# A change to a kernel

A Trainium2 kernel in Tile for eight cores. Each change is traced through the code before it is run; then its result is given, and at the end why.

## The reference

~~~python
import jax, jax.numpy as jnp
from jax import lax
import numpy as np
D_MODEL = 2048
BATCH = 1
SEQ = 256
DEPTH = 2
CHUNK = 64
EPS = 1e-6
A_BLOCK = 128
A_GROUPS = 4
A_WIDTH = D_MODEL // 2
A_GROUP_DIM = A_WIDTH // A_GROUPS
B_WINDOWS = (2, 4, 8, 16)
B_GROUPS = len(B_WINDOWS)
B_WIDTH = D_MODEL // 2
B_GROUP_DIM = B_WIDTH // B_GROUPS
EVEN_IN = 2 * A_WIDTH + B_WIDTH
EVEN_MIX = A_WIDTH + B_WIDTH
C_HEADS = 16
C_HEAD_DIM = 128
C_WIDTH = C_HEADS * C_HEAD_DIM
Q_BLOCK = 128
ODD_IN = 3 * C_WIDTH + C_HEADS
D_FF = 5632
CONV_WIDTH = 3
N_EVEN = (DEPTH + 1) // 2
N_ODD = DEPTH // 2
kernel_name = 'hybrid_gmlp_pool_fox_encoder'
def rms_norm(x, g):
    x32 = x.astype(jnp.float32)
    y = x32 * lax.rsqrt(jnp.mean(x32 * x32, axis=-1, keepdims=True) + EPS)
    return (y * g.astype(jnp.float32)).astype(x.dtype)
def group_layer_norm(v, g, b):
    v32 = v.astype(jnp.float32)
    mu = jnp.mean(v32, axis=-1, keepdims=True)
    var = jnp.mean(jnp.square(v32 - mu), axis=-1, keepdims=True)
    y = (v32 - mu) * lax.rsqrt(var + EPS) * g.astype(jnp.float32) + b.astype(jnp.float32)
    return y.astype(v.dtype)
def block_causal_mask(n):
    c = jnp.arange(n) // CHUNK
    return c[:, None] >= c[None, :]
def spatial_gating(z, ln_g, ln_b, w_s, b_s):
    bsz, s, _ = z.shape
    u = z[..., :A_WIDTH]
    v = z[..., A_WIDTH:].reshape(bsz, s, A_GROUPS, A_GROUP_DIM)
    v = group_layer_norm(v, ln_g, ln_b)
    v = v.reshape(bsz, s // A_BLOCK, A_BLOCK, A_GROUPS, A_GROUP_DIM)
    w = jnp.where(block_causal_mask(A_BLOCK)[None], w_s, jnp.zeros((), w_s.dtype))
    gate = jnp.einsum('gts,bnsgd->bntgd', w, v) + b_s.T[None, None, :, :, None]
    return u * gate.reshape(bsz, s, A_WIDTH)
def multiscale_pool(p, w_pool, scale):
    bsz, s, _ = p.shape
    p = p.reshape(bsz, s, B_GROUPS, B_GROUP_DIM)
    pos = jnp.arange(s)
    outs = []
    for j, w in enumerate(B_WINDOWS):
        xg = p[:, :, j, :]
        x32 = xg.astype(jnp.float32)
        cs = jnp.cumsum(x32, axis=1)
        lagged = jnp.pad(cs, ((0, 0), (w, 0), (0, 0)))[:, :s]
        count = jnp.minimum(pos + 1, w).astype(jnp.float32)[None, :, None]
        d = ((cs - lagged) / count - x32).astype(p.dtype)
        outs.append(d @ w_pool[j])
    return jnp.concatenate(outs, axis=-1) * scale
def forgetting_attention(q, k, v, log_f):
    bsz, s, h, dh = q.shape
    c = jnp.cumsum(log_f, axis=1).transpose(0, 2, 1)
    scale = dh ** -0.5
    outs = []
    for i in range(s // Q_BLOCK):
        q0 = i * Q_BLOCK
        kl = q0 + Q_BLOCK
        logits = jnp.einsum('bqhd,bkhd->bhqk', q[:, q0:kl], k[:, :kl]).astype(jnp.float32) * scale
        logits = logits + c[:, :, q0:kl, None] - c[:, :, None, :kl]
        causal = (q0 + jnp.arange(Q_BLOCK))[:, None] >= jnp.arange(kl)[None, :]
        logits = jnp.where(causal, logits, -jnp.inf)
        probs = jax.nn.softmax(logits, axis=-1).astype(v.dtype)
        outs.append(jnp.einsum('bhqk,bkhd->bqhd', probs, v[:, :kl]))
    return jnp.concatenate(outs, axis=1)
def conv_ffn(h, w_up, conv_w, conv_b, w_down):
    s = h.shape[1]
    up = h @ w_up
    padded = jnp.pad(up, ((0, 0), (CONV_WIDTH - 1, 0), (0, 0)))
    conv = conv_b
    for j in range(CONV_WIDTH):
        conv = conv + padded[:, j:j + s] * conv_w[j]
    gate, val = conv[..., :D_FF], conv[..., D_FF:]
    return (jax.nn.silu(gate) * val) @ w_down
def setup_float32(seed: int = 0) -> dict:
    key = jax.random.key(0)
    ks = jax.random.split(key, 20)
    f32 = jnp.float32
    def nrm(k, shape, scale):
        return jax.random.normal(k, shape, f32) * scale
    return {
        'x': nrm(ks[0], (BATCH, SEQ, D_MODEL), 1.0),
        'norm_mix_g': 1.0 + nrm(ks[1], (DEPTH, D_MODEL), 0.05),
        'norm_ffn_g': 1.0 + nrm(ks[2], (DEPTH, D_MODEL), 0.05),
        'final_norm_g': 1.0 + nrm(ks[3], (D_MODEL,), 0.05),
        'w_in_even': nrm(ks[4], (N_EVEN, D_MODEL, EVEN_IN), D_MODEL ** -0.5),
        'ln_v_g': 1.0 + nrm(ks[5], (N_EVEN, A_GROUPS, A_GROUP_DIM), 0.05),
        'ln_v_b': nrm(ks[6], (N_EVEN, A_GROUPS, A_GROUP_DIM), 0.02),
        'w_spatial': nrm(ks[7], (N_EVEN, A_GROUPS, A_BLOCK, A_BLOCK), A_BLOCK ** -0.5),
        'b_spatial': 1.0 + nrm(ks[8], (N_EVEN, A_GROUPS, A_BLOCK), 0.1),
        'w_pool': nrm(ks[9], (N_EVEN, B_GROUPS, B_GROUP_DIM, B_GROUP_DIM), B_GROUP_DIM ** -0.5),
        'pool_scale': 1.0 + nrm(ks[10], (N_EVEN, B_WIDTH), 0.1),
        'w_out_even': nrm(ks[11], (N_EVEN, EVEN_MIX, D_MODEL), EVEN_MIX ** -0.5),
        'w_in_odd': nrm(ks[12], (N_ODD, D_MODEL, ODD_IN), D_MODEL ** -0.5),
        'b_forget': jax.random.uniform(ks[13], (N_ODD, C_HEADS), f32, 1.0, 5.0),
        'w_out_odd': nrm(ks[14], (N_ODD, C_WIDTH, D_MODEL), C_WIDTH ** -0.5),
        'w_up': nrm(ks[15], (DEPTH, D_MODEL, 2 * D_FF), D_MODEL ** -0.5),
        'conv_w': nrm(ks[16], (DEPTH, CONV_WIDTH, 2 * D_FF), CONV_WIDTH ** -0.5),
        'conv_b': nrm(ks[17], (DEPTH, 2 * D_FF), 0.02),
        'w_down': nrm(ks[18], (DEPTH, D_FF, D_MODEL), D_FF ** -0.5),
    }
def reference_float32(x, norm_mix_g, norm_ffn_g, final_norm_g, w_in_even, ln_v_g, ln_v_b,
              w_spatial, b_spatial, w_pool, pool_scale, w_out_even, w_in_odd,
              b_forget, w_out_odd, w_up, conv_w, conv_b, w_down):
    bsz, s, _ = x.shape
    for i in range(DEPTH):
        h = rms_norm(x, norm_mix_g[i])
        if i % 2 == 0:
            e = i // 2
            p = h @ w_in_even[e]
            z = jax.nn.gelu(p[..., :2 * A_WIDTH], approximate=False)
            y_a = spatial_gating(z, ln_v_g[e], ln_v_b[e], w_spatial[e], b_spatial[e])
            y_b = multiscale_pool(p[..., 2 * A_WIDTH:], w_pool[e], pool_scale[e])
            mix = jnp.concatenate([y_a, y_b], axis=-1) @ w_out_even[e]
        else:
            o = i // 2
            p = h @ w_in_odd[o]
            q = p[..., :C_WIDTH].reshape(bsz, s, C_HEADS, C_HEAD_DIM)
            k = p[..., C_WIDTH:2 * C_WIDTH].reshape(bsz, s, C_HEADS, C_HEAD_DIM)
            v = p[..., 2 * C_WIDTH:3 * C_WIDTH].reshape(bsz, s, C_HEADS, C_HEAD_DIM)
            f_logit = (p[..., 3 * C_WIDTH:] + b_forget[o]).astype(jnp.float32)
            log_f = jax.nn.log_sigmoid(f_logit)
            att = forgetting_attention(q, k, v, log_f).reshape(bsz, s, C_WIDTH)
            mix = att @ w_out_odd[o]
        x = x + mix
        x = x + conv_ffn(rms_norm(x, norm_ffn_g[i]), w_up[i], conv_w[i], conv_b[i], w_down[i])
    return rms_norm(x, final_norm_g)
_drawn_inputs = setup_float32
def setup_float32(seed=0):
    import zlib
    import numpy as np
    out = dict(_drawn_inputs(seed))
    spreads = {}
    factors = {'ln_v_g': 3.074, 'ln_v_b': 7.312, 'conv_b': 3.409}
    for name, (base, spread) in spreads.items():
        noise = np.random.default_rng([zlib.crc32(name.encode()), seed]).standard_normal(out[name].shape)
        drawn = base * np.exp(spread * noise) if base else spread * noise
        out[name] = __import__('jax').numpy.asarray(drawn.astype(out[name].dtype))
    for name, factor in factors.items():
        out[name] = (out[name] * factor).astype(out[name].dtype)
    return out
def setup_inputs():
    return {k: jnp.asarray(v).astype(jnp.bfloat16) for k, v in setup_float32(0).items()}
def reference(**inputs):
    out = reference_float32(**{k: v.astype(jnp.float32) for k, v in inputs.items()})
    return jax.tree.map(lambda v: v.astype(jnp.bfloat16), out)
~~~

## The kernel

This version passes the check below.

~~~python
import numpy as np
import ml_dtypes
from concourse import mybir
import concourse.bass as bass
bf = mybir.dt.bfloat16
f32 = mybir.dt.float32
AF = mybir.ActivationFunctionType
ALU = mybir.AluOpType
AX = mybir.AxisListType
ET = mybir.EngineType
GROUPS = [list(range(8))]
D, KB, T = 2048, 16, 128
FF, FC = 5632, 704
EPS = 1e-6
WINDOWS = (2, 4, 8, 16)
def input_shard_spec():
    ab = ("core_a", "core_b")
    al = ("core_a", "core_b", "hbm")
    return {
        "w_spatial": (None, ab, None, None),
        "b_spatial": (None, ab, None),
        "ln_v_g": (None, ab, None),
        "ln_v_b": (None, ab, None),
        "w_pool": (None, ab, None, None),
        "pool_scale": (None, ab),
        "w_out_odd": (None, al, None),
        "w_down": (None, al, None),
    }
def _tables():
    b16 = ml_dtypes.bfloat16
    k = np.arange(128)
    ident = np.eye(128)
    neg_u = -(k[:, None] <= k[None, :]).astype(np.float64)
    neg_1 = -np.ones((128, 128))
    mask = np.where(k[None, :] > k[:, None], -1e30, 0.0)
    m32 = np.arange(32)
    sel = [((k[:, None] % 16 == m32[None, :] % 16) & (m32[None, :] // 16 == c)) for c in range(2)]
    oh = np.zeros((128, 4, 128))
    for n in range(4):
        for q in range(8):
            oh[n * 8 + q, n, k // 16 == q] = 1
    const = np.concatenate([neg_u, neg_1, mask], axis=1).astype(b16)
    sel = np.concatenate(sel, axis=1).astype(b16)
    oh = oh.reshape(128, 512)[0:32].astype(b16)
    tab = np.zeros((8, 128, 5, 128), b16)
    own = np.zeros((8, 128, 2, 32), b16)
    for core in range(8):
        for c in range(2):
            own[core, :, c] = (k[:, None] == core * 16 + m32[None, :] % 16) & (m32[None, :] // 16 == c)
        if core % 2 == 0:
            tab[core, :, 0] = ident
            continue
        w = WINDOWS[core // 2]
        s, t = k[:, None], k[None, :]
        cnt = np.minimum(k + 1, w)
        inside = ((s <= t) & (s > t - w)).astype(np.float64)
        b0 = inside / cnt - ident
        hi = b0.astype(b16)
        tab[core, :, 1] = hi
        tab[core, :, 2] = b0 - hi.astype(np.float64)
        tab[core, :, 3] = inside / w - ident
        tab[core, :, 4] = (s - 128 > t - w) / w
    tab = np.concatenate([own.reshape(8, 128, 64), tab.reshape(8, 128, 640)], axis=2)
    return ident.astype(b16), const, sel, oh, tab
def kernel(tc, ins, outs):
    from contextlib import ExitStack
    with ExitStack() as st:
        _body(tc, tc.nc, ins, outs[0], st)
def _sync_dep(tc, frm, to, why):
    tc.add_manual_dep(frm.ins, to.ins.name, mybir.DependencyInfo(mybir.DependencyClass.Sync, mybir.DependencyReason.DATA), reason=why)
class _Side:
    def __init__(self, gen):
        self.gen, self.ready, self.done, self.result, self.count = gen, 0.0, False, None, 0
    def upto(self, weave, count):
        while self.count < count:
            self.step(weave)
    def step(self, weave):
        self.count += 1
        try:
            cost, wait = next(self.gen)
            weave.t += cost
            self.ready = weave.t + wait
        except StopIteration as e:
            self.done, self.result = True, e.value
class _Weave:
    def __init__(self):
        self.t, self.sides, self.later, self.seq = 0.0, [], [], 0
    def start(self, gen):
        s = _Side(gen)
        s.step(self)
        self.sides.append(s)
        return s
    def at(self, delay, fn):
        self.seq += 1
        self.later.append((self.t + delay, self.seq, fn))
        self.later.sort(key=lambda e: e[:2])
    def _run_later(self, limit):
        while self.later and self.later[0][0] <= limit:
            self.later.pop(0)[2]()
    def flush(self):
        self._run_later(float("inf"))
    def tick(self, cost):
        self.t += cost
        while True:
            due = [s for s in self.sides if not s.done and s.ready <= self.t]
            s = min(due, key=lambda s: s.ready) if due else None
            self._run_later(min(self.t, s.ready) if s else self.t)
            if s is None:
                break
            s.step(self)
        self.sides = [s for s in self.sides if not s.done]
    def finish(self, side):
        while not side.done:
            s = min((s for s in self.sides if not s.done), key=lambda s: s.ready)
            self.t = max(self.t, s.ready)
            self._run_later(self.t)
            s.step(self)
        return side.result
def _body(tc, nc, ins, out, st):
    pid = nc.sync.partition_id()
    gpid = nc.gpsimd.partition_id()
    ident_np, const_np, sel_np, oh_np, tab_np = _tables()
    sel_d = nc.inline_tensor(sel_np, name="tab_sel")
    oh_d = nc.inline_tensor(oh_np, name="tab_oh")
    ident_d = nc.inline_tensor(ident_np, name="tab_ident")
    const_d = nc.inline_tensor(const_np, name="tab_const")
    tab_d = nc.inline_tensor(tab_np, name="tab_core")
    wp = st.enter_context(tc.sbuf_pool(name="weights", bufs=1))
    ap_ = st.enter_context(tc.sbuf_pool(name="acts", bufs=1))
    sc = st.enter_context(tc.sbuf_pool(name="scratch", bufs=2))
    ps_mm = st.enter_context(tc.psum_pool(name="ps_mm", bufs=5))
    ps_tr = st.enter_context(tc.psum_pool(name="ps_tr", bufs=2))
    ps_f = st.enter_context(tc.psum_pool(name="ps_f", bufs=1))
    wz = ap_.tile([128, 512], bf, name="wz")
    nc.vector.memset(wz[:], 0.0)
    wz1 = ap_.tile([1, 128], bf, name="wz1")
    nc.vector.memset(wz1[:], 1.0)
    def warm(n, spare=False):
        f = mm_tile() if spare else ps_f.tile([128, 512], f32, name="fold")
        for _ in range(n):
            nc.tensor.matmul(f[:], wz[:, 0:128], wz[:], start=True, stop=True)
    def mm_tile():
        return ps_mm.tile([128, 512], f32, name="mm")
    def tr_tile():
        return ps_tr.tile([128, 4, 128], bf, name="tr")
    x = ins["x"]
    W = _Weave()
    big = []
    limit = [4000]
    def load(dst, src, kb, after=None):
        i = nc.sync.dma_start(out=dst, in_=src)
        acc = 0
        for j, k in reversed(big):
            acc += k
            if acc >= limit[0]:
                _sync_dep(tc, i, j, "load window")
                break
        if gate[0] is not None:
            _sync_dep(tc, i, gate[0], "load gate")
        big.append((i, kb))
        return i
    gate = [None]
    xin = [sc.tile([128, D], bf, name=f"xin{n}", tag="psum_out") for n in range(2)]
    idt = ap_.tile([128, 128], bf, name="idt")
    ident = idt[:]
    g0row = ap_.tile([16, 128], bf, name="g0row")
    nc.sync.dma_start(out=idt[:], in_=ident_d[:, :])
    nc.scalar.dma_start(out=xin[0][:, 0:1024], in_=x[0, 0:128, 0:1024])
    nc.scalar.dma_start(out=xin[0][:, 1024:2048], in_=x[0, 0:128, 1024:2048])
    nc.scalar.dma_start(out=g0row[:], in_=ins["norm_mix_g"][0].rearrange("(k p) -> k p", p=128))
    nc.scalar.preload_act_table_set("gelu_and_others")
    wsr = ap_.tile([128, 128], bf, name="wsr")
    bsr = ap_.tile([128, 1], bf, name="bsr")
    brow = ap_.tile([1, 768], bf, name="brow")
    for i, r in enumerate((ins["ln_v_g"][0], ins["ln_v_b"][0], ins["pool_scale"][0:1])):
        nc.gpsimd.dma_start(out=brow[:, 256 * i:256 * i + 256], in_=r)
    craw = ap_.tile([8, 2, 704], bf, name="craw")
    for v in range(2):
        nc.gpsimd.dma_start(out=craw[0:6, v, :], in_=ins["conv_w"].rearrange("l j c -> j l c")[:, :, bass.ds(gpid * FC + v * FF, FC)])
        nc.gpsimd.dma_start(out=craw[6:8, v, :], in_=ins["conv_b"][:, bass.ds(gpid * FC + v * FF, FC)])
    grow = ap_.tile([32, 256], bf, name="grow")
    wie = ins["w_in_even"][0].rearrange("(k p) n -> p k n", p=128)
    bcast = ap_.tile([128, 768], bf, name="bcast")
    lng, lnb, pscr = (bcast[:, 256 * i:256 * i + 256] for i in range(3))
    win = {}
    for c, base in (("v", (pid // 2) * 256 + 1024), ("u", (pid // 2) * 256 + (pid % 2) * 2048)):
        win[c] = []
        for q in range(2):
            w = wp.tile([128, 8, 256], bf, name=f"win{c}{q}")
            load(w[:], wie[:, 8 * q:8 * q + 8, bass.ds(base, 256)], 512)
            win[c].append(w)
            if c == "u" and q == 0:
                load(wsr[:], ins["w_spatial"][0, 0], 32)
                with nc.allow_non_contiguous_dma(reason="128 biases"):
                    load(bsr[:], ins["b_spatial"][0].rearrange("o p -> p o"), 16)
    load(xin[1][:], x[0, 128:256, :], 512)
    tabs = ap_.tile([128, 704], bf, name="tab")
    tab = tabs[:, 64:704].rearrange("p (a b) -> p a b", b=128)
    mine = [tabs[:, 32 * c:32 * c + 32] for c in range(2)]
    tab_src = tab_d[bass.ds(pid, 1)].squeeze(0)
    load(tabs[:, 0:448], tab_src[:, 0:448], 112)
    wpl = ap_.tile([128, 2, 256], bf, name="wpl")
    load(wpl[:], ins["w_pool"][0, 0].rearrange("(c p) o -> p c o", p=128), 128)
    wo_e = [wp.tile([128, D], bf, name=f"woe{i}") for i in range(2)]
    for i in range(2):
        load(wo_e[i][:].rearrange("p (k f) -> p k f", k=2), ins["w_out_even"][0][bass.ds((pid // 2) * 256 + (pid % 2) * 1024, 256), i * 1024:i * 1024 + 1024].rearrange("(k p) f -> p k f", p=128), 512)
    load(tabs[:, 448:704], tab_src[:, 448:704], 64)
    selt = ap_.tile([128, 64], bf, name="selt")
    load(selt[:], sel_d[:, :], 32)
    sel = [selt[:, 0:32], selt[:, 32:64]]
    em = ap_.tile([128, 128], f32, name="em")
    oht = ap_.tile([32, 512], bf, name="oht")
    load(oht[:], oh_d[:, :], 16)
    nc.sync.dma_start(out=grow[0:16, :], in_=ins["norm_ffn_g"].rearrange("l (r f) -> (l r) f", f=256))
    nc.sync.dma_start(out=grow[16:24, :], in_=ins["norm_mix_g"][1].rearrange("(r f) -> r f", f=256))
    nc.sync.dma_start(out=grow[24:32, :], in_=ins["final_norm_g"].rearrange("(r f) -> r f", f=256))
    onehot = oht[:].rearrange("p (n m) -> p n m", n=4)
    ct = ap_.tile([128, const_np.shape[1]], bf, name="ct")
    neg_u1 = ct[:, 0:256]
    neg_u = ct[:, 0:128]
    cmask = ct[:, 256:384]
    bfr = ap_.tile([128, 2], bf, name="bfr")
    gn = ap_.tile([128, 4, 256], bf, name="gn")
    G_FFN0, G_FFN1, G_MIX1, G_FINAL = range(4)
    limit[0] = 880
    def load_up(l, ch, t):
        src = ins["w_up"][l].rearrange("(k p) n -> p k n", p=128)
        o, wd, nk = ((0, 256, 8), (256, 448, 4))[ch]
        t[ch] = [[], []]
        for v in range(2):
            for q in range(16 // nk):
                w = wp.tile([128, nk, wd], bf, name=f"up{ch}{v}_{q}")
                load(w[:], src[:, q * nk:q * nk + nk, bass.ds(pid * FC + v * FF + o, wd)], 128 * nk * wd * 2 // 1024)
                t[ch][v].append(w)
                yield
    def up_w(t, v, m, k, width=128):
        ch, o = (0, m * 128) if m < 2 else (1, (m - 2) * 128)
        nk = 8 if ch == 0 else 4
        return t[ch][v][k // nk][:, k % nk, o:o + width]
    def down_tile(l, i):
        alias = ["winv0", "winv1", "winu0", "winu1", "woe0", "woe1"]
        return wp.tile([128, D if i < 5 else D // 2], bf, name=f"dn{l}_{i}", tag=f"dn{i}" if l == 0 or i == 5 else alias[i])
    def load_down(l, tiles):
        for i in range(6):
            w = down_tile(l, i)
            if i < 5:
                load(w[:], ins["w_down"][l, i * 128:i * 128 + 128, :], 512)
            else:
                src = ins["w_down"][l, 640:704, :].rearrange("p (a h f) -> p a h f", h=2, f=512)
                for h in range(2):
                    load(w[64 * h:64 * h + 64, :].rearrange("p (a f) -> p a f", a=2), src[:, :, h, :], 128)
            tiles.append(w)
            yield
    def load_in_odd():
        load(ct[:], const_d[:, :], 100)
        load(bfr[:], ins["b_forget"][0, bass.ds(pid * 2, 2)].partition_broadcast(128), 8)
        src = ins["w_in_odd"][0].rearrange("(k p) n -> p k n", p=128)
        wio['f'] = wp.tile([128, KB, 2], bf, name="wiof")
        with nc.allow_non_contiguous_dma(reason="two forget columns"):
            load(wio['f'][:], src[:, :, bass.ds(pid * 2 + 3 * 2048, 2)], 64)
        for s in (0, 1, 2):
            wio[s] = []
            for q in range(2):
                w = wp.tile([128, 8, 256], bf, name=f"wio{s}_{q}")
                load(w[:], src[:, 8 * q:8 * q + 8, bass.ds(pid * 256 + s * 2048, 256)], 512)
                wio[s].append(w)
                yield
        for i in range(2):
            wo_o.append(wp.tile([128, D], bf, name=f"woo{i}"))
            load(wo_o[i][:], ins["w_out_odd"][0, i * 128:i * 128 + 128, :], 512)
            yield
    up, dn = {0: {}, 1: {}}, {0: [], 1: []}
    mhalf = ap_.tile([128, 1], f32, name="mhalf")
    nc.vector.memset(mhalf[:], -0.5)
    epst = ap_.tile([128, 1], f32, name="epst")
    nc.vector.memset(epst[:], EPS)
    def rstd_of(dst, src, scale, eps=EPS):
        v = sc.tile([128, 1], f32, name="rs_v")
        nc.vector.tensor_scalar(v[:], src, scale, eps, ALU.mult, ALU.add)
        nc.gpsimd.tensor_tensor(dst, v[:], mhalf[:], ALU.pow)
    xres = [ap_.tile([128, 256], f32, name=f"xres{n}") for n in range(2)]
    wst = ap_.tile([128, 128], bf, name="wst")
    bs = ap_.tile([128, 1], f32, name="bs")
    wps = ap_.tile([128, 2, 256], bf, name="wps")
    bfg = ap_.tile([128, 2], f32, name="bfg")
    cc = ap_.tile([128, 11, 8], f32, name="cc")
    gt0 = ap_.tile([128, KB], f32, name="gt0")
    def setup_even():
        t1 = tr_tile()
        nc.tensor.transpose(t1[:, 0, :], wsr[:], ident)
        nc.vector.tensor_copy(wst[:], t1[:, 0, :])
        nc.vector.memset(wst[64:128, 0:64], 0.0)
        nc.vector.tensor_copy(bs[:], bsr[:])
    id32 = ap_.tile([128, 128], f32, name="id32")
    def setup_wps():
        nc.vector.tensor_tensor(wps[:], wpl[:], pscr.unsqueeze(1).to_broadcast([128, 2, 256]), ALU.mult)
    def own_rows(m, n):
        for q in (0, 2, 4, 6, 1, 3, 5, 7):
            j = q // 2 * 32
            nc.tensor.matmul(m[j:j + 32, 0:256], mine[q % 2], xin[n][:, q * 256:q * 256 + 256], start=q % 2 == 0, stop=q % 2 == 1, tile_position=(0, j), skip_group_check=True)
        return m
    def own_copy(m, n):
        nc.vector.tensor_copy(xres[n][:], m[:, 0:256])
    def broadcast_rows():
        a, b = mm_tile(), ps_f.tile([128, 512], f32, name="fold")
        one = wz1[:]
        nc.tensor.matmul(a[:], one, brow[:, 0:512], start=True, stop=True)
        nc.tensor.matmul(b[:, 0:256], one, brow[:, 512:768], start=True, stop=True)
        nc.scalar.activation(bcast[:, 0:512], a[:], AF.Copy)
        nc.scalar.activation(bcast[:, 512:768], b[:, 0:256], AF.Copy)
    def gains(m, i):
        nc.tensor.matmul(m[:, 256:512], onehot[0:32, i, :], grow[:], start=True, stop=True)
        nc.vector.tensor_copy(gn[:, i, :], m[:, 256:512])
    def setup_conv():
        t2 = tr_tile()
        t2v = t2[:].rearrange("p a b -> p (a b)")
        for m in range(5):
            nc.tensor.transpose(t2v[:, 16 * m:16 * m + 8], craw[:, 0, m * 128:m * 128 + 128], ident[0:8, 0:8])
            nc.tensor.transpose(t2v[:, 16 * m + 8:16 * m + 16], craw[:, 1, m * 128:m * 128 + 128], ident[0:8, 0:8])
        nc.tensor.transpose(t2v[0:64, 80:88], craw[:, 0, 640:704], ident[0:8, 0:8])
        nc.tensor.transpose(t2v[64:128, 80:88], craw[:, 1, 640:704], ident[0:8, 0:8])
        nc.vector.tensor_copy(cc[:].rearrange("p a b -> p (a b)"), t2v[:, 0:88])
    delay = [0.0]
    def collect(dst, src, stream, **pattern):
        with tc.collective(replica_groups=GROUPS, shared_outs=[dst], sems=1, stream=stream) as col:
            (sem,) = col.sems
            inc = col.remote_dma_broadcast_einops(dst, src, remote_sem=sem, **pattern)
            col.wait_inc(sem, inc, acquire=[dst])
    class Send:
        def __init__(self, n):
            self.n, self.r = n, []
        def half(self, src, first=0):
            w = src.shape[-1]
            if first == 0:
                self.r.append(sc.tile([128, D // 2], bf, name="rcv", bufs=4))
            collect(self.r[-1][:, first:first + w], src, f"fold{self.n}{len(self.r)}{first}", rearrange="R (S p) f -> S (R p) f")
    def exchange(send, gi, last=False, slack=0.0, sent=None, late=0.0, pace=0.6, spread=False):
        n = send.n
        end = last and n == 1
        if end:
            f = ps_f.tile([128, 512], f32, name="fold")
            nc.tensor.matmul(f[:, 0:256], id32[:], xres[n][:], start=True, stop=False, skip_group_check=True)
        yield 0.0, 3.0 + delay[0] + slack + late
        if not end:
            f = ps_f.tile([128, 512], f32, name="fold")
        for q in (0, 2, 1, 3, 4, 5, 6, 7) if end else (0, 2, 1, 3, 4, 6, 5, 7):
            j = q // 2 * 32
            nc.tensor.matmul(f[j:j + 32, 0:256], sel[q % 2], send.r[q // 4][:, q % 4 * 256:q % 4 * 256 + 256], start=q % 2 == 0 and not end, stop=q % 2 == 1, tile_position=(0, j), skip_group_check=True)
        xr = xres[n]
        junk = sc.tile([128, 256], bf, name="junk2", bufs=1)
        ssq = sc.tile([128, 1], f32, name="ssq2")
        if end:
            nc.scalar.activation(junk[:], f[:, 0:256], AF.Square, accum_out=ssq[:])
        else:
            nc.vector.tensor_tensor(xr[:], f[:, 0:256], xr[:], ALU.add)
            nc.vector.scalar_tensor_tensor(junk[:], xr[:], 1.0, xr[:], ALU.mult, ALU.mult, accum_out=ssq[:])
        rs = sc.tile([128, 1], f32, name="rs2")
        yield 0.0, 0.0
        if last:
            xg = sc.tile([128, 256], f32, name="xg", tag="pe")
            nc.vector.tensor_tensor(xg[:], f[:, 0:256] if end else xr[:], gn[:, gi, :], ALU.mult)
            yield 0.4, 1.2 + slack
            m = mm_tile() if end else f[:, 256:512]
            nc.tensor.matmul(m[:, 0:1], em[:], ssq[:], start=True, stop=True, skip_group_check=True)
            if end:
                nc.scalar.activation(rs[:], m[:, 0:1], AF.Abs_reciprocal_sqrt, bias=epst[:])
            else:
                rstd_of(rs[:], m[:, 0:1], 1.0)
            yield 0.2, 0.8 + slack
            h = sc.tile([128, 256], bf, name="hsend", bufs=8)
            nc.vector.tensor_scalar(h[:], xg[:], rs[:], None, ALU.mult)
            parts = 4 if end else 2
            w = D // parts
            every = sc.tile([128, D], bf, name="last", tag="ag", bufs=3)
            for i in range(parts):
                a = every[:, i * w:i * w + w]
                collect(a, h[128 // parts * i:128 // parts * (i + 1), :], f"norm{n}{i}", repeat="R (q p) f -> S (R p) (q f)", sizes={"q": 8 // parts})
                nc.sync.dma_start(out=out[0, n * 128:n * 128 + 128, i * w:i * w + w], in_=a)
            return None
        xg = sc.tile([128, 256], bf, name="xgb")
        nc.vector.tensor_tensor(xg[:], xr[:], gn[:, gi, :], ALU.mult)
        yield 0.4, 1.2 + slack
        nc.tensor.matmul(f[:, 256:257], em[:], ssq[:], start=True, stop=True, skip_group_check=True)
        v = sc.tile([128, 1], f32, name="rs_v")
        nc.scalar.activation(v[:], f[:, 256:257], AF.Copy, bias=EPS)
        nc.gpsimd.tensor_tensor(rs[:], v[:], mhalf[:], ALU.pow)
        yield 0.1, 0.3
        t = tr_tile()
        for i in range(2):
            nc.tensor.transpose(t[:, i, :], xg[:, i * 128:i * 128 + 128], ident)
        xt = sc.tile([128, 256], bf, name="xt")
        nc.scalar.activation(xt[:].rearrange("f (q s p) -> f s q p", s=2, p=16), t[:, 0:2, :].rearrange("f s (q p) -> f s q p", p=16), AF.Copy)
        yield 0.13, pace + slack
        nc.tensor.matmul(f[:, 272:288], rs[:].to_broadcast([128, 128]), em[:, 0:16], start=True, stop=True, skip_group_check=True)
        if spread:
            yield 0.13, 0.25
        h = sc.tile([128, 256], bf, name="hsend", bufs=8)
        done = nc.vector.scalar_tensor_tensor(h[:].rearrange("f (k p) -> f k p", p=16), xt[:].rearrange("f (k p) -> f k p", p=16), D / 8.0, f[:, 272:288].unsqueeze(1).to_broadcast([128, 16, 16]), ALU.mult, ALU.mult)
        a = sc.tile([128, 8, 256], bf, name="ag", bufs=3)
        collect(a[:], h[:], f"norm{n}", repeat="R f x -> S f R x")
        if sent is not None:
            sent(done)
        yield 0.13, 3.3 + delay[0] + slack
        return a[:].rearrange("f r (k p) -> f k r p", p=16)
    evac = [None]
    def rows(tiles):
        return lambda k, o, w: tiles[k][:, o:o + w]
    def out_proj(n, lhs, rhs, table=None, between=None, middle=None, split=False):
        p_t = sc.tile([128, D], bf, name="psum_out", tag="psum_out")
        send = Send(n)
        nk = len(lhs)
        if table is not None:
            W.at(3.3 if nk > 2 else 0.0, lambda: nc.scalar.preload_act_table_set(table))
        def row(k):
            return lhs[k].get() if isinstance(lhs[k], Block) else lhs[k]
        for pair in range(2):
            if pair == 1:
                W.flush()
                if between is not None:
                    between()
            cols = [(0, 512), (512, 512)] if pair == 0 else [(1024, 512), (1536, 256), (1792, 256)]
            if middle is not None and pair == 0:
                cols.append((1024, 512))
            early = [ms[2]] if middle is not None and pair == 1 else []
            ms = early + [mm_tile() for _ in cols[len(early):]]
            started = {0} if early else set()
            def mms(i, ks, stop=False):
                o, w = cols[i]
                for k in ks:
                    nc.tensor.matmul(ms[i][:, 0:w], row(k), rhs(k, o, w), start=i not in started, stop=stop and ks[-1] == k, skip_group_check=True)
                    started.add(i)
                    if not stop or ks[-1] != k:
                        W.tick(w * 0.00052)
            def tails(stop=()):
                for i in range(len(cols)):
                    o, w = cols[i]
                    h = o // 512 % 2
                    rs = slice(64 * h, 64 * h + 64)
                    c = pair * 512 + o % 512
                    nc.tensor.matmul(ms[i][:, 0:w], row(5)[rs, :], rhs(5, c, w)[rs, :], start=False, stop=i in stop, tile_position=(64 * h, 0), skip_group_check=True)
            def store(i):
                o, w = cols[i]
                if (i + pair) % 2 == 0:
                    nc.vector.tensor_copy(p_t[:, o:o + w], ms[i][:, 0:w])
                else:
                    evac[0] = nc.scalar.activation(p_t[:, o:o + w], ms[i][:, 0:w], AF.Copy)
                W.tick(w * 0.00052)
            if nk == 2 and pair == 0 and middle is not None:
                mms(0, (0,))
                middle()
                mms(1, (0,))
                mms(2, (0,))
                for i in range(2):
                    mms(i, (1,), True)
                    store(i)
            elif nk == 2:
                for i in range(len(cols)):
                    mms(i, (1,) if i in started else (0, 1), True)
                    store(i)
            elif pair == 0:
                for i in range(2):
                    mms(i, range(4))
                tails()
                W.tick(0.3)
                for i in range(2):
                    mms(i, (4,), True)
                    store(i)
            else:
                mms(0, range(5))
                mms(1, (0,))
                mms(2, (0,))
                tails((0,))
                store(0)
                if split:
                    send.half(p_t[:, 1024:1536])
                for i in (1, 2):
                    mms(i, range(1, 5), True)
                    store(i)
            if split and pair == 1:
                send.half(p_t[:, 1536:2048], 512)
            else:
                send.half(p_t[:, 1024 * pair:1024 * pair + 1024])
        return send
    class Even:
        p_keep = {}
        def __init__(self, n):
            self.n, self.m = n, {}
        def norm(self):
            junk = sc.tile([128, D], bf, name="junk", tag="ag", bufs=3)
            self.ssq = sc.tile([128, 1], f32, name="ssq")
            nc.scalar.activation(junk[:], xin[self.n][:], AF.Square, accum_out=self.ssq[:])
        def rstd(self):
            self.rs = sc.tile([128, 1], f32, name="rsx")
            rstd_of(self.rs[:], self.ssq[:], 1.0 / D)
        def xt(self, parts=(0, 1, 2, 3)):
            n = self.n
            if parts[0] == 0:
                self.ht = sc.tile([128, KB, T], bf, name="ht")
            for b in parts:
                t = tr_tile()
                for i in range(4):
                    kk = 4 * b + i
                    nc.tensor.transpose(t[:, i, :], xin[n][:, kk * 128:kk * 128 + 128], ident)
                if n == 1 and b == 1:
                    for i in range(4):
                        kk = 4 * b + i
                        nc.scalar.activation(self.ht[:, kk, :], t[:, i, :], AF.Copy, scale=gt0[:, kk:kk + 1])
                else:
                    nc.vector.tensor_tensor(self.ht[:, 4 * b:4 * b + 4, :], t[:], gt0[:, 4 * b:4 * b + 4].unsqueeze(2).to_broadcast([128, 4, 128]), ALU.mult)
                W.tick(0.3)
        def mm(self, c, quarters=(0, 1, 2, 3)):
            if quarters[0] == 0:
                self.m[c] = mm_tile()
            for q in quarters:
                for k in range(4 * q, 4 * q + 4):
                    nc.tensor.matmul(self.m[c][:, 0:256], self.ht[:, k, :], win[c][k // 8][:, k % 8, :], start=k == 0, stop=k == KB - 1)
                W.tick(0.53)
        def v(self):
            zv = sc.tile([128, 256], f32, name="zv", tag="pe")
            nc.scalar.activation(zv[:], self.m["v"][:, 0:256], AF.Gelu, scale=self.rs[:])
            bst = sc.tile([128, 6], f32, name="bst")
            nc.vector.bn_stats(bst[:], zv[:])
            mv = sc.tile([128, 2], f32, name="mv")
            nc.vector.bn_aggr(mv[:], bst[:])
            vn = sc.tile([128, 256], f32, name="vn", tag="pe")
            rs = sc.tile([128, 1], f32, name="rsv")
            rstd_of(rs[:], mv[:, 1:2], 1.0)
            self.zv, self.mv, self.vn, self.rv = zv, mv, vn, rs
            if self.n == 1:
                self.v1()
        def v1(self):
            nc.vector.scalar_tensor_tensor(self.vn[:], self.zv[:], self.mv[:, 0:1], lng, ALU.subtract, ALU.mult)
        def v2(self):
            self.vl = sc.tile([128, 256], bf, name="vl")
            nc.vector.scalar_tensor_tensor(self.vl[:], self.vn[:], self.rv[:], lnb, ALU.mult, ALU.add)
        def u(self, between=lambda: None):
            pt = sc.tile([128, 256], bf, name="ptok")
            self.p_keep[self.n] = pt
            nc.scalar.activation(pt[:], self.m["u"][:, 0:256], AF.Copy, scale=self.rs[:])
            between()
            self.ut = sc.tile([128, 256], bf, name="ut")
            nc.scalar.activation(self.ut[:], self.m["u"][:, 0:256], AF.Gelu, scale=self.rs[:])
        def gate(self):
            g = mm_tile()
            nc.tensor.matmul(g[:, 0:256], wst[:], self.vl[:], start=True, stop=True)
            self.ya = sc.tile([128, 256], bf, name="ya")
            nc.vector.scalar_tensor_tensor(self.ya[:], g[:, 0:256], bs[:], self.ut[:], ALU.add, ALU.mult)
            W.tick(0.15)
        def pool(self):
            n = self.n
            d = mm_tile()
            bands = [(0, 1), (0, 2)] if n == 0 else [(1, 3), (0, 4)]
            for i in range(2):
                for a, (src, b) in enumerate(bands):
                    nc.tensor.matmul(d[:, i * 128:i * 128 + 128], self.p_keep[src][:, i * 128:i * 128 + 128], tab[:, b, :], start=a == 0, stop=a == 1)
            self.d = sc.tile([128, 2, 128], bf, name="dpool")
            nc.scalar.activation(self.d[:].rearrange("p a b -> p (a b)"), d[:, 0:256], AF.Copy)
            W.tick(0.27)
        def combine(self):
            y = mm_tile()
            for i in range(2):
                cs = slice(i * 128, i * 128 + 128)
                for a in range(2):
                    nc.tensor.matmul(y[:, cs], wps[:, a, cs], self.d[:, a, :], start=a == 0, stop=False)
                nc.tensor.matmul(y[:, cs], self.ya[:, cs], tab[:, 0, :], start=False, stop=True)
            self.yt = sc.tile([128, 2, 128], bf, name="yt")
            nc.vector.tensor_copy(self.yt[:].rearrange("p a b -> p (a b)"), y[:, 0:256])
            W.tick(0.4)
        def project(self, between=None):
            def half(k, o, w):
                c = k * 1024 + o % 1024
                return wo_e[o // 1024][:, c:c + w]
            return out_proj(self.n, [self.yt[:, 0, :], self.yt[:, 1, :]], half, between=between)
    act5 = [[ap_.tile([128, 128], bf, name=f"act5_{l}_{n}") for n in range(2)] for l in range(2)]
    class Block:
        def __init__(self, ap):
            self.ap, self.done = ap, False
        def get(self):
            if not self.done:
                W.flush()
            assert self.done
            return self.ap
    carry = ap_.tile([128, 11, 2], f32, name="carry")
    edge = ap_.tile([128, 11, 2], f32, name="edge")
    def edges(l, ms):
        u, e = carry[:, ms, :], edge[:, ms, :]
        t0, t1 = (cc[:, ms, 2 * j + l:2 * j + l + 1] for j in range(2))
        nc.vector.tensor_tensor(e, u, t0.to_broadcast(e.shape), ALU.mult)
        nc.vector.tensor_tensor(u[:, :, 0:1], u[:, :, 1:2], t1, ALU.mult)
        nc.vector.tensor_tensor(e[:, :, 0:1], e[:, :, 0:1], u[:, :, 0:1], ALU.add)
    def conv(c, psum, l, n, m, then):
        tap = lambda j: cc[:, m, 2 * j + l:2 * j + l + 1]
        def first():
            nc.scalar.activation(c[:], psum[:, 0:128], AF.Identity, scale=tap(2), bias=tap(3))
            if n == 0:
                nc.scalar.activation(carry[:, m, :], psum[:, 126:128], AF.Copy)
        def add(o, src, j):
            nc.vector.scalar_tensor_tensor(o, src, tap(j), o, ALU.mult, ALU.add)
        def second():
            add(c[:, 1:128], psum[:, 0:127], 1)
            if n == 1:
                nc.vector.tensor_tensor(c[:, 0:2], c[:, 0:2], edge[:, m, :], ALU.add)
        def third():
            add(c[:, 2:128], psum[:, 0:126], 0)
        for delay, fn in ((0.1, first), (0.75, second), (1.1, third), *((1.45 + 0.3 * i, f) for i, f in enumerate(then))):
            W.at(delay, fn)
    def ffn_gates(l, n, ht, ms, groups):
        ps = {m: mm_tile() for m in ms}
        for q in range(4):
            for m in ms:
                for k in range(4 * q, 4 * q + 4):
                    nc.tensor.matmul(ps[m][:, 0:128], up_w(up[l], 0, m, k), ht[:, k], start=k == 0, stop=k == KB - 1)
                W.tick(0.27)
                if q == 3:
                    dst = sc.tile([128, 128], f32, name="cg", bufs=3)
                    sg = sgs[n, m] = sc.tile([128, 128], bf, name="sg", bufs=8)
                    conv(dst, ps[m], l, n, 2 * m, (lambda sg=sg, cg=dst: nc.scalar.activation(sg[:], cg[:], AF.Silu),))
        for g in groups:
            W.at(2.6, lambda g=g: edges(l, g))
    def ffn_up(l, n, ht, items, groups=()):
        for item in items:
            m, halves = item if isinstance(item, tuple) else (item, None)
            if m < 5:
                for half in (0, 1) if halves is None else (halves,):
                    if half == 0:
                        dst = sc.tile([128, 128], f32, name="cg", bufs=3)
                        sg = sgs[n, m] = sc.tile([128, 128], bf, name="sg", bufs=8)
                        def then(sg=sg, cg=dst):
                            nc.scalar.activation(sg[:], cg[:], AF.Silu)
                    else:
                        dst = sc.tile([128, 128], f32, name="cvv", bufs=3)
                        blk = blocks[n, m] = Block(sc.tile([128, 128], bf, name=f"act{m}")[:])
                        def then(sg=sgs[n, m], cvv=dst, blk=blk):
                            nc.vector.tensor_tensor(blk.ap, sg[:], cvv[:], ALU.mult)
                            blk.done = True
                    m_t = mm_tile()
                    for k in range(KB):
                        nc.tensor.matmul(m_t[:, 0:128], up_w(up[l], half, m, k), ht[:, k], start=k == 0, stop=k == KB - 1)
                        if k % 4 == 3:
                            W.tick(0.27)
                    conv(dst, m_t, l, n, 2 * m + half, (then,))
            else:
                m_t = mm_tile()
                for k in range(KB):
                    for half in range(2):
                        nc.tensor.matmul(m_t[64 * half:64 * half + 64, 0:128], up_w(up[l], half, m, k, 64), ht[:, k], start=k == 0, stop=k == KB - 1, tile_position=(0, 64 * half), skip_group_check=True)
                    if k % 4 == 3:
                        W.tick(0.27)
                cg = sc.tile([128, 128], f32, name="cg", bufs=3)
                sg = sc.tile([128, 128], f32, name="sg5", bufs=1)
                blk = blocks[n, 5] = Block(act5[l][n][:])
                def silu5(sg=sg, cg=cg):
                    nc.scalar.activation(sg[64:128, :], cg[0:64, :], AF.Silu)
                def mult5(sg=sg, cg=cg, blk=blk):
                    for o in (0, 64):
                        nc.vector.tensor_tensor(blk.ap[o:o + 64, :], sg[64:128, :], cg[64:128, :], ALU.mult)
                    blk.done = True
                conv(cg, m_t, l, n, 10, (silu5, mult5))
        if n == 0:
            for ms in groups:
                W.at(2.6, lambda ms=ms: edges(l, ms))
    sgs, blocks = {}, {}
    def ffn_down(l, n, table=None, split=False):
        return out_proj(n, [blocks[n, m] for m in range(6)], rows(dn[l]), table, split=split)
    kv = {}
    def odd(n, ht, copied=None):
        hs = sc.tile([128, KB, T], bf, name="ht")
        for b in range(2):
            nc.vector.tensor_copy(hs[:, 8 * b:8 * b + 8, :].rearrange("f k (r p) -> f k r p", p=16), ht[:, 8 * b:8 * b + 8])
        qt = sc.tile([128, 2, 128], bf, name="qt", tag="yt")
        kt = sc.tile([128, 2, 128], bf, name="kt")
        def qk(a, b):
            m1 = mm_tile()
            for k in range(KB):
                nc.tensor.matmul(m1[:, 0:128], wio[b][k // 8][:, k % 8, a * 128:a * 128 + 128], ht[:, k], start=k == 0, stop=k == KB - 1)
                if k % 4 == 3:
                    W.tick(0.27)
            if b == 0:
                return nc.scalar.activation(qt[:, a, :], m1[:, 0:128], AF.Copy, scale=128.0 ** -0.5)
            else:
                nc.scalar.activation(kt[:, a, :], m1[:, 0:128], AF.Copy)
        done = qk(0, 0)
        if copied is not None:
            copied(done)
        mv = mm_tile()
        for k in range(KB):
            nc.tensor.matmul(mv[:, 0:2], hs[:, k, :], wio['f'][:, k, :], start=k == 0, stop=k == KB - 1)
        z = sc.tile([128, 2], f32, name="fz")
        nc.vector.tensor_tensor(z[:], mv[:, 0:2], bfg[:], ALU.add)
        e = sc.tile([128, 2], f32, name="fe")
        nc.vector.tensor_scalar(e[:], z[:], -1.0, None, ALU.mult)
        nc.vector.tensor_tensor(e[:], z[:], e[:], ALU.min)
        nc.scalar.activation(e[:], e[:], AF.Exp)
        l1 = sc.tile([128, 2], f32, name="fl")
        nc.scalar.activation(l1[:], e[:], AF.Ln, bias=1.0)
        lf = sc.tile([128, 2], f32, name="flf")
        nc.vector.scalar_tensor_tensor(lf[:], z[:], 0.0, l1[:], ALU.min, ALU.subtract)
        hi = sc.tile([128, 2, 128], bf, name="lhi", tag="ut")
        nc.vector.tensor_copy(hi[:], lf[:].unsqueeze(2).to_broadcast([128, 2, 128]))
        lo = sc.tile([128, 2, 128], bf, name="llo", tag="ya")
        nc.vector.tensor_tensor(lo[:], lf[:].unsqueeze(2).to_broadcast([128, 2, 128]), hi[:], ALU.subtract)
        W.tick(0.6)
        vt = sc.tile([128, 2, 128], bf, name="vt", tag="dpool")
        vm = {}
        def v(a, ks):
            if a not in vm:
                vm[a] = mm_tile()
            for k in ks:
                nc.tensor.matmul(vm[a][:, 0:128], hs[:, k, :], wio[2][k // 8][:, k % 8, a * 128:a * 128 + 128], start=k == 0, stop=k == KB - 1)
                if k % 4 == 3:
                    W.tick(0.27)
            if ks[-1] == KB - 1:
                if n == 0 and a == 1:
                    nc.scalar.activation(vt[:, a, :], vm[a][:, 0:128], AF.Copy)
                else:
                    nc.vector.tensor_copy(vt[:, a, :], vm[a][:, 0:128])
        kv[n] = (kt, vt, hi, lo)
        kl = 128 * (n + 1)
        ss = []
        pts = []
        def probs_t(h, pb):
            t = tr_tile()
            for b in range(n + 1):
                nc.tensor.transpose(t[:, b, :], pb[:, b * 128:b * 128 + 128], ident)
            ptt = sc.tile([128, 2, 128], bf, name="ptt")
            if h == 1:
                nc.vector.tensor_copy(ptt[:, 0:n + 1, :], t[:, 0:n + 1, :])
            else:
                nc.scalar.activation(ptt[:, 0:n + 1, :], t[:, 0:n + 1, :], AF.Copy)
            pts.append(ptt)
        qk(0, 1)
        qk(1, 0)
        qk(1, 1)
        pb = {}
        for h in range(2):
            soft = softmax(logits(n, h, qt, hi, lo), kl)
            next(soft)
            W.tick(0.3)
            W.at(1.0, lambda h=h, soft=soft: pb.update({h: next(soft)}))
        v(0, range(KB))
        if not pb:
            W.flush()
        probs_t(0, pb[0])
        if n == 1:
            nc.scalar.preload_act_table_set("silu_and_others")
        cut = 8 + 2 * n
        v(1, range(cut))
        att = [None, None]
        def attend(h):
            o = mm_tile()
            for b in range(n + 1):
                nc.tensor.matmul(o[:, 0:128], kv[b][1][:, h, :], pts[h][:, b, :], start=b == 0, stop=b == n)
            at = sc.tile([128, 128], bf, name=f"att{h}")
            if h == 0 and n == 1:
                nc.vector.tensor_copy(at[:], o[:, 0:128])
            else:
                nc.scalar.activation(at[:], o[:, 0:128], AF.Copy)
            att[h] = at[:]
            W.tick(0.2)
        attend(0)
        v(1, range(cut, KB))
        if 1 not in pb:
            W.flush()
        probs_t(1, pb[1])
        return out_proj(n, att, rows(wo_o), middle=lambda: attend(1))
    def logits(n, a, qt, hi, lo):
        s = mm_tile()
        for b in range(n + 1):
            nc.tensor.matmul(s[:, b * 128:b * 128 + 128], qt[:, a, :], kv[b][0][:, a, :], start=b == 0, stop=False, skip_group_check=True)
        if n == 1:
            for x_ in kv[0][2:]:
                nc.tensor.matmul(s[:, 0:256], x_[:, a, :], neg_u1, start=False, stop=False, skip_group_check=True)
        dg = s[:, n * 128:n * 128 + 128]
        for x_ in (hi, lo):
            nc.tensor.matmul(dg, x_[:, a, :], neg_u, start=False, stop=False, skip_group_check=True)
        nc.tensor.matmul(dg, ident, cmask, start=False, stop=True, skip_group_check=True)
        return s
    def softmax(s, kl):
        mx = sc.tile([128, 1], f32, name="mx")
        nc.vector.reduce_max(mx[:], s[:, 0:kl], axis=AX.X)
        nc.vector.tensor_scalar(mx[:], mx[:], -1.0, None, ALU.mult)
        pe = sc.tile([128, 256], f32, name="pe", tag="pe")
        sm = sc.tile([128, 1], f32, name="smx")
        nc.scalar.activation(pe[:, 0:kl], s[:, 0:kl], AF.Exp, bias=mx[:], accum_out=sm[:])
        yield
        nc.vector.reciprocal(sm[:], sm[:])
        pb = sc.tile([128, 256], bf, name="pb")
        nc.vector.tensor_scalar(pb[:, 0:kl], pe[:, 0:kl], sm[:], None, ALU.mult)
        yield pb
    def program():
        warm(7)
        t0 = tr_tile()
        nc.tensor.transpose(t0[:, 0, 0:KB], g0row[:], ident[0:16, 0:16])
        nc.vector.tensor_copy(gt0[:], t0[:, 0, 0:KB])
        e0, e1 = Even(0), Even(1)
        from itertools import chain
        queue = chain(load_up(0, 0, up[0]), load_up(0, 1, up[0]), load_down(0, dn[0]), load_in_odd(), load_up(1, 0, up[1]), load_up(1, 1, up[1]), load_down(1, dn[1]))
        def take(k, after=None):
            gate[0] = after
            for _ in range(k):
                next(queue, None)
            gate[0] = None
        e0.norm()
        e0.xt((0, 1, 2))
        e0.mm("v", (0,))
        e0.xt((3,))
        e0.rstd()
        e0.mm("v", (1, 2, 3))
        e0.v()
        warm(4)
        broadcast_rows()
        e0.mm("u", (0, 1))
        setup_even()
        e0.mm("u", (2, 3))
        e0.u()
        e0.v1()
        e0.v2()
        e0.gate()
        e1.xt((0,))
        setup_wps()
        e0.pool()
        e1.xt((1,))
        own = own_rows(ps_f.tile([128, 512], f32, name="fold"), 0)
        e0.combine()
        e1.norm()
        e1.mm("v", (0,))
        e1.xt((2, 3))
        nc.gpsimd.tensor_copy(id32[:], ident)
        def sent0(i):
            take(1, i)
        def sent1(i):
            limit[0] = 1500
            take(13, i)
            limit[0] = 880
            take(2)
        take(1)
        x0 = W.start(exchange(e0.project(e1.rstd), G_FFN0, sent=sent0, late=3.0))
        take(3, evac[0])
        e1.mm("v", (1, 2, 3))
        own_copy(own, 0)
        nc.vector.tensor_scalar(em[:].rearrange("p (a b) -> p a b", b=16), selt[:, 0:16].unsqueeze(1).to_broadcast([128, 8, 16]), 1.0 / D, None, ALU.mult)
        e1.v()
        e1.mm("u", (0, 1))
        x0.upto(W, 2)
        gains(mm_tile(), G_FFN0)
        e1.v2()
        x0.upto(W, 3)
        e1.mm("u", (2, 3))
        e1.u(lambda: x0.upto(W, 4))
        warm(2, True)
        e1.gate()
        e1.pool()
        x0.upto(W, 5)
        warm(1, True)
        x0.upto(W, 6)
        e1.combine()
        setup_conv()
        own_copy(own_rows(mm_tile(), 1), 1)
        x1 = W.start(exchange(e1.project(), G_FFN0, sent=sent1, pace=0.45))
        limit[0] = 1500
        take(3, evac[0])
        nc.scalar.preload_act_table_set("silu_and_others")
        delay[0] = 1.0
        A = (0, 1)
        gates, vals = [(m, 0) for m in (2, 3, 4)], [(m, 1) for m in (2, 3, 4)]
        h0 = W.finish(x0)
        ffn_up(0, 0, h0, A, (slice(0, 4),))
        ffn_gates(0, 0, h0, (2, 3, 4), (slice(4, 10, 2),))
        h1 = W.finish(x1)
        ffn_up(0, 1, h1, A)
        for j in (G_MIX1, G_FFN1, G_FINAL):
            W.at(1.5 * j, lambda j=j: gains(mm_tile(), j))
        ffn_up(0, 1, h1, gates)
        ffn_up(0, 0, h0, vals[:2] + [5] + vals[2:], (slice(5, 11, 2), slice(10, 11)))
        x0 = W.start(exchange(ffn_down(0, 0), G_MIX1))
        take(3, evac[0])
        ffn_up(0, 1, h1, vals[:2] + [5] + vals[2:])
        x1 = W.start(exchange(ffn_down(0, 1, "natural_log_exp_and_others"), G_MIX1, slack=0.3, late=-0.6, pace=1.0, spread=True, sent=lambda i: take(1, i)))
        take(4, evac[0])
        nc.vector.tensor_copy(bfg[:], bfr[:])
        h0 = W.finish(x0)
        y0 = W.start(exchange(odd(0, h0), G_FFN1, late=0.8, pace=1.3, spread=True, sent=lambda i: take(2, i)))
        take(5, evac[0])
        h1 = W.finish(x1)
        y1 = W.start(exchange(odd(1, h1), G_FFN1, slack=0.7, sent=lambda i: take(7, i)))
        take(5, evac[0])
        h0 = W.finish(y0)
        ffn_up(1, 0, h0, (0, 1, 2, 3, 5, 4), (slice(0, 11),))
        x0 = W.start(exchange(ffn_down(1, 0), G_FINAL, True, slack=0.7))
        h1 = W.finish(y1)
        ffn_up(1, 1, h1, (0, 1, 2, 3, 5, 4))
        x1 = W.start(exchange(ffn_down(1, 1, "abs_reciprocal_sqrt_and_small", split=True), G_FINAL, True))
        W.finish(x0)
        W.finish(x1)
    wio, wo_o = {}, []
    with tc.manual_schedule(engines={ET.PE, ET.Activation, ET.DVE}):
        program()
~~~

## The check

Each version is built for the chip and then run in the instruction-level simulator with its race detector on. The run must end, and the outputs must be finite and agree with the reference within bounds. A version can fail by a data race, a semaphore race, a deadlock, NaN or inf, wrong values, a read of memory that it has not written, or a refusal by the build. The simulator fills memory that was never written with NaN and refuses most reads of bytes that still belong to an earlier tile. Tile gives a tile its slot at its first write; tiles of one tag take their slots in the order in which the code first writes them, while other ready work may be reordered; a deadlock over slots is found when the kernel is built. The race detector takes semaphore waits and drains, with what follows from them, as order. Queue order serves between TensorE's matmuls and transposes, except in the row-tile case below; on another engine it does not order a compute instruction's write after an earlier compute instruction's read, whatever the distance. It also counts as data races, when nothing orders them, two engines on one PSUM bank and 32-partition quadrant, reads included; two matmuls from different row tiles of one tiling mode into one bank and quadrant; and two Pool instructions in which different Q7 cores both read or both write the same 16 partitions, the cores being counted from each operand's start partition. A wait on an engine's compute instruction covers its earlier compute instructions. Most reads of SBUF or PSUM bytes last written under another tensor's name are refused, padding included.

## Change 1, to the kernel above

~~~diff
--- before.py
+++ after.py
@@ -540,9 +540,10 @@
             between()
             self.ut = sc.tile([128, 256], bf, name="ut")
             nc.scalar.activation(self.ut[:], self.m["u"][:, 0:256], AF.Gelu, scale=self.rs[:])
-        def gate(self):
+        def gate(self, before=lambda: None):
             g = mm_tile()
             nc.tensor.matmul(g[:, 0:256], wst[:], self.vl[:], start=True, stop=True)
+            before()
             self.ya = sc.tile([128, 256], bf, name="ya")
             nc.vector.scalar_tensor_tensor(self.ya[:], g[:, 0:256], bs[:], self.ut[:], ALU.add, ALU.mult)
             W.tick(0.15)
@@ -561,8 +562,10 @@
             for i in range(2):
                 cs = slice(i * 128, i * 128 + 128)
                 for a in range(2):
-                    nc.tensor.matmul(y[:, cs], wps[:, a, cs], self.d[:, a, :], start=a == 0, stop=False)
-                nc.tensor.matmul(y[:, cs], self.ya[:, cs], tab[:, 0, :], start=False, stop=True)
+                    nc.tensor.matmul(y[:, cs], wps[:, a, cs], self.d[:, a, :], start=a == 0, stop=False, skip_group_check=True)
+            for i in range(2):
+                cs = slice(i * 128, i * 128 + 128)
+                nc.tensor.matmul(y[:, cs], self.ya[:, cs], tab[:, 0, :], start=False, stop=True, skip_group_check=True)
             self.yt = sc.tile([128, 2, 128], bf, name="yt")
             nc.vector.tensor_copy(self.yt[:].rearrange("p a b -> p (a b)"), y[:, 0:256])
             W.tick(0.4)
@@ -810,14 +813,13 @@
         warm(4)
         broadcast_rows()
         e0.mm("u", (0, 1))
+        e0.v1()
+        e0.v2()
         setup_even()
         e0.mm("u", (2, 3))
         e0.u()
-        e0.v1()
-        e0.v2()
-        e0.gate()
+        e0.gate(setup_wps)
         e1.xt((0,))
-        setup_wps()
         e0.pool()
         e1.xt((1,))
         own = own_rows(ps_f.tile([128, 512], f32, name="fold"), 0)
~~~

### Trace

1. The diff, hunk by hunk.
   - `Even.gate` gains a callback `before`, run between the `g` matmul and the write of `ya` (tag `ya`).
   - `Even.combine`: the four `wps` matmuls into `y` (one `mm` tile, one 2 KiB bank, columns 0:256) now all precede the two `ya` matmuls. All six carry `skip_group_check=True`.
   - `program`: `e0.v1()` and `e0.v2()` move ahead of `setup_even()`, touching `vn` and `vl`. `setup_wps` moves from after `e1.xt((0,))` into `e0.gate`, touching `wps`, `wpl` and `pscr`.

2. Moved `v1`/`v2`: are their inputs written first? `v1` reads `zv`, `mv`, `vn` and `lng`. `e0.v()` fills the first two and assigns `vn`, and `broadcast_rows()` fills `bcast[:, 0:512]`, which holds `lng` and `lnb`. Both calls still come before `v1`. `v2` reads `rv`, made by `rstd_of` in `e0.v()`; the Pool op there depends only on `v[:]` and `mhalf`. Every producer precedes its reader. VectorE then does `v1`, `v2`, the `wst` copy, the memset of `wst[64:128, 0:64]` and the `bs` copy, all before the gate matmul reads `wst`.

3. Could the move close a wait cycle? `v2` waits on Pool, which waits on a VectorE op already issued in `e0.v()`. The `wst` copy waits for a TensorE transpose, itself waiting on the `wsr` load. None of these waits on a VectorE op placed later than `v2`, so no cycle forms. The tag `vl` sees the same first-write order, e0 then e1.

4. Moved `setup_wps`: it reads `wpl`, loaded well before `program()` is called, and `pscr` = `bcast[:, 512:768]`, written by `broadcast_rows()`. VectorE may now stall for the `wpl` load ahead of `ya`, but that load carries no gate dependency, since `gate[0]` is None there. The first reader of `wps` is `e0.combine()`, later in the code. In `e1.gate()` the default lambda does nothing, so `wps` is not rewritten.

5. `combine` on the bank, in issue order. The tile is `[128, 512]` f32, 2048 bytes per partition, exactly one bank, and each output spans all four quadrants.
   - i=0, a=0: `start=True`, columns 0:128 overwritten and their written-bits set.
   - i=0, a=1: adds. Columns 0:128 now hold the full pool product.
   - i=1, a=0: `start=True`, columns 128:256. The Trainium skill's PSUM page says a first matmul clears the bits, though not the data, over the whole 2 KiB bank on the quadrants written. The bits of columns 0:128 are therefore cleared.
   - i=1, a=1: adds into columns 128:256.
   - `ya`, i=0: `start=False`, columns 0:128. The bits are clear, so it overwrites instead of adding.
   - `ya`, i=1: `start=False`, columns 128:256. The bits are set, so it adds.

   Before the change, the i=0 `ya` matmul preceded the second `start=True`, so its sum was complete when the bits went. The same page describes this fault for two open groups in one bank and says it raises no error. TensorE order is kept by its queue, so this happens on every schedule.

6. Does the lost term matter on each core? `_tables` gives even cores `tab[core, :, 0] = ident` with bands 1 to 4 zero, so `d` is 0 and the lost product is 0. Even cores come out right. Odd cores `continue` past nothing: they get bands 1 to 4 and leave `tab[:, 0, :]` zero. Their `ya` term is finite times 0, namely 0, and it replaces the pool result in columns 0:128. So `yt[:, 0, :]` becomes 0 on cores 1, 3, 5 and 7, for both n=0 and n=1.

7. Size of the damage: 128 of 256 pooled output channels per odd core vanish, 512 of the 2048 rows of mix that feed `w_out_even`. These are not cancelling terms; they enter `xres` and every later layer. Everything stays finite, since `ya` on odd cores is built from written, finite data.

8. Would a check stop it before the outputs are compared? The added `skip_group_check=True` takes these matmuls out of the group check, as in `logits`, so that check does not stop them. Shapes, dtypes and operands are unchanged. The only reader of `y` is the `yt` copy after the last matmul, so no bank race is added.

9. Weighing. The moved vector work closes on steps 2 to 4. The certain fault is step 5: the second `start=True` clears the first half's bits, and odd cores lose half their pool branch. The forecast is a run that ends with finite but wrong outputs.

Verdict before the run: it gives wrong values (chance of passing: 3 in 100).

### Result

The version gave wrong values.

~~~text
AssertionError: relative error 2.867361e-01 > 2e-2
assert 0.2867361455434909 < 0.02
~~~

## Trying a fix

Step 5 of the trace found this fault: the `i=1`, `a=0` matmul with `start=True` clears the bits of columns 0:128 of `y`. The relative error 2.867361e-01 against the bound 2e-2 fits the pool half lost on odd cores. A repair must leave one start per bank.

~~~diff
--- before.py
+++ after.py
@@ -563,5 +563,5 @@
                 cs = slice(i * 128, i * 128 + 128)
                 for a in range(2):
-                    nc.tensor.matmul(y[:, cs], wps[:, a, cs], self.d[:, a, :], start=a == 0, stop=False, skip_group_check=True)
+                    nc.tensor.matmul(y[:, cs], wps[:, a, cs], self.d[:, a, :], start=i == 0 and a == 0, stop=False, skip_group_check=True)
             for i in range(2):
                 cs = slice(i * 128, i * 128 + 128)
~~~

The only start in `combine` now clears the whole bank on all four quadrants. The first matmul into columns 128:256 finds clear bits and overwrites, and both `ya` matmuls find set bits and add. `logits` already relies on this idiom. The order of instructions and the operands stay as they were in a run that reached the output comparison, so a hidden race or deadlock is unlikely; a second numerical fault is the small remaining risk. Chance of passing: 96 in 100.

The patched version passed the check.

The run confirms that the patch cures the fault; it was not run on a chip. The patch gives up no part of the change and adds no order. The cause's "A repair must leave one start per bank" is false: the kernel before the change starts both column halves and passes. Putting each `ya` matmul back after its own `wps` pair is another place to mend. The moved `v1`, `v2` and `setup_wps` passed together, not each alone.

## Why change 1 failed

The rule comes from the Trainium skill's PSUM page: a first matmul clears the written-bits of the whole bank on the quadrants it writes, leaving the data. Before the change each `ya` matmul came straight after its own `wps` pair, so the first half was complete before the second start.

A chip would be harmed: the page gives this overwrite as measured on trn2, with no error raised.

The trace in hindsight. The forecast before the first run was right. Step 5 decided it, and step 6 placed the loss on odd cores.

Step 2 is false where it lists `vn` among what `v1` reads: in `v1` the operand `self.vn[:]` is the output, and the inputs are `zv`, `mv` and `lng`. Its conclusion stands.

The patched version bears out steps 3 and 4 and the conclusion of step 2 on the moved vector work: it keeps `v1` and `v2` ahead of `setup_even()` and `setup_wps` inside `e0.gate`, and passes.

To carry over. When matmuls of several accumulation groups in one PSUM bank are reordered, check that no group that has already written still has a non-start matmul to come after another group's `start=True` on the same quadrants, especially where `skip_group_check=True` is added with the reorder.
